# A change to a kernel

A Trainium2 kernel in Tile. Each change is traced through the code before it is run; then its result is given, and at the end why.

## The inputs

From the reference program:

~~~python
D_MODEL = 1024
BATCH = 1
SEQ = 256
DEPTH = 2
CTX_LEN = 256
GRID_W = 64
EPS = 1e-6
N_MOD = 9
D_FF = 2816
FNET_GROUPS = 4
FNET_GROUP_DIM = 128
FNET_DIM = FNET_GROUPS * FNET_GROUP_DIM
NA_HEADS = 8
NA_HEAD_DIM = 64
NA_DIM = NA_HEADS * NA_HEAD_DIM
NA_KH = 8
NA_KW = 16
AB_IN_DIM = FNET_DIM + 3 * NA_DIM
AB_OUT_DIM = FNET_DIM + NA_DIM
MLA_HEADS = 8
MLA_NOPE = 128
MLA_ROPE = 64
MLA_V = 128
MLA_Q_RANK = 384
MLA_KV_RANK = 128
MLA_IN_DIM = MLA_Q_RANK + MLA_KV_RANK + MLA_ROPE
ROPE_BASE = 10000.0
Q_BLOCK = 128
N_EVEN = (DEPTH + 1) // 2
N_ODD = DEPTH // 2
DEPTH_2 = 1
ATTN_GROUPS = ((128, 1), (512, 4), (2048, 16))
N_ATTN_GROUPS = 3
HEADS_PER_GROUP = 8
HEAD_DIM_A = 64
ATTN_GROUP_WIDTH = HEADS_PER_GROUP * HEAD_DIM_A
ATTN_QKV_WIDTH = N_ATTN_GROUPS * ATTN_GROUP_WIDTH
DN_HEADS = 8
DN_HEAD_DIM = 128
DN_WIDTH = DN_HEADS * DN_HEAD_DIM
CONV_WIDTH = 4
CHUNK = 64
N_EXPERT_GROUPS = 4
EXPERTS_PER_GROUP = 4
N_EXPERTS = N_EXPERT_GROUPS * EXPERTS_PER_GROUP
def setup_inputs(seed=0):
    out = dict(first_inputs(seed))
    for name, value in second_inputs(seed + 1).items():
        if name != "x":
            out[name + "_2"] = value
    return out
def setup_inputs(seed=0):
    import zlib
    import numpy as np
    out = dict(_drawn_inputs(seed))
    spreads = {}
    factors = {'norm_g': 3.672,
     'ab_rpb': 8.0,
     'mla_g_q': 8.0,
     'mla_g_kv': 8.0,
     'q_norm_2': 5.176,
     'k_norm_2': 8.0,
     'dn_out_norm_2': 2.88,
     'b_router_group_2': 5.364,
     'b_router_expert_2': 8.0,
     'norm_ple_2': 18.278}
    for name, (base, spread) in spreads.items():
        noise = np.random.default_rng([zlib.crc32(name.encode()), seed]).standard_normal(out[name].shape)
        drawn = base * np.exp(spread * noise) if base else spread * noise
        out[name] = __import__('jax').numpy.asarray(drawn.astype(out[name].dtype))
    for name, factor in factors.items():
        out[name] = (out[name] * factor).astype(out[name].dtype)
    return out
~~~

## The kernel

This version passes the check below. Parts that the changes do not touch are left out, as marked.

~~~python
import math
from contextlib import ExitStack
import numpy as np
import concourse.bass as bass
import concourse.tile as tile
from concourse import mybir
from concourse._compat import with_exitstack
F32 = mybir.dt.float32
F32R = mybir.dt.float32r
AF = mybir.ActivationFunctionType
ALU = mybir.AluOpType
AX = mybir.AxisListType
PSUM = bass.MemoryType.PSUM
D = 1024
KD = 8
S = 256
EPS = 1e-6
# ... lines 18 to 30 left out
    off, arrays, at = {}, [], 0
# ... lines 32 to 37 left out
def _constants():
# ... lines 39 to 42 left out
    base = _pack(dict(ident=np.eye(128), ones=np.ones((128, 128)), sel=sel))
# ... lines 44 to 69 left out
    triu = (i[:, None] <= i[None]).astype(np.float32)
    late = np.where(i[:, None] <= i[None], 0, NEG)
    levels = []
    for lv in range(7):
        b = 1 << lv
        levels.append((i[:, None] // (2 * b) == i[None] // (2 * b)) & ((i[:, None] // b) % 2 == 0) & ((i[None] // b) % 2 == 1))
    pick1, pick2 = np.zeros((2, 128, 96))
# ... lines 77 to 83 stand in the diff
CONST = _constants()
def _cols(a):
    return np.asarray(a, np.float32).reshape(-1, 128).T
def _rows(a):
    return np.broadcast_to(np.asarray(a, np.float32).reshape(1, -1), (128, np.size(a)))
def layout(i):
    conv = np.asarray(i["conv_w_2"])[0].reshape(4, 24, 128).transpose(2, 1, 0).reshape(128, 96)
# ... lines 91 to 106 left out
    out = {"vecs": vecs, "bias": b, "xt": xt, "pt": np.asarray(i["p_2"])[0, 0].T,
# ... lines 108 to 130 left out
class Stream:
    RAW = 3
    PARTS = 6
    HALF = 1024
# ... lines 135 to 149 left out
    def _source(self, i, e=0):
        name, idx, k0, kn, c0, cn = self.order[i][:6]
        src = self.tensors[name]
        for j in idx:
            src = src[j]
        if self.order[i][-1] == "pair":
            src = src[k0 + e]
            k0 = 0
        return src[k0 * 128:(k0 + kn) * 128, :].rearrange("(k p) c -> p k c", p=128), kn, c0, cn
    def _load(self, i, e):
        rows, kn, c0, cn = self._source(i, e)
# ... lines 161 to 163 left out
        if kind is None or kind == "pair":
            nc.sync.dma_start(out=t[:, 0:kn * cn].rearrange("p (k c) -> p k c", k=kn), in_=rows[:, :, c0:c0 + cn])
        elif kind == "twice":
            v = t[:, 0:2 * kn * cn].rearrange("p (k r c) -> p k r c", k=kn, r=2)
            for r in range(2):
                nc.sync.dma_start(out=v[:, :, r, :], in_=rows[:, :, c0:c0 + cn])
        else:
            h0, hn, d0, dn = kind
            v = t[:, 0:kn * hn * dn].rearrange("p (k h d) -> p k h d", k=kn, h=hn)
            for k in range(kn):
                nc.sync.dma_start(out=v[:, k], in_=rows[:, k, :].rearrange("p (h d) -> p h d", d=192)[:, h0:h0 + hn, d0:d0 + dn])
# ... lines 175 to 187 left out
        per = max(1, self.HALF // cn)
        return cn, per, [(k, min(per, kn - k)) for k in range(0, kn, per)]
    def _split(self, i, u, eng):
        cn, per, units = self._units(i)
        k, n = units[u][0] * cn, units[u][1] * cn
        if eng is None and u in self.aside:
            eng = self.nc.gpsimd
        self.parts.setdefault(i, []).append(self.split(self.raw[i, 0][:, k:k + n], n, eng))
    def split(self, r, n, eng=None):
        hi, lo = [self.pool.tile([128, self.HALF], F32R, tag=t, bufs=self.PARTS, name=t) for t in ("hi", "lo")]
        self.nc.scalar.copy(hi[:, 0:n], r)
        (eng or self.nc.vector).tensor_tensor(out=lo[:, 0:n], in0=r, in1=hi[:, 0:n].bitcast(F32), op=ALU.subtract)
        return hi, lo
    def _whole(self, i, e):
        place = self.wide[i, e]
        if place != "r":
            rows, kn, c0, cn = self._source(i, e)
            n = {"h": 1, "p": 2, "s": 4, "x": 4}[place]
            t = []
            for h in range(n):
                if place == "p":
                    t.append(self.pool.tile([128, self.HALF], F32, tag=("hi", "lo")[h], bufs=self.PARTS, name="whole"))
# ... lines 210 to 213 left out
                self.nc.sync.dma_start(out=t[h].rearrange("p (k c) -> p k c", c=min(w, cn)),
                                       in_=rows[:, k:k + max(1, w // cn), c0 + c:c0 + c + min(w, cn)])
# ... lines 216 to 246 left out
    def take(self, *key, held=0):
# ... lines 248 to 261 left out
        cn, per, units = self._units(i)
        halves = self.parts.pop(i)
        assert len(halves) == len(units)
        def part(k, c, w=128):
            hi, lo = halves[k // per]
            o = (k % per) * cn + c
            return hi[:, o:o + w], lo[:, o:o + w]
# ... lines 269 to 273 left out
    def add(self, gen, after=None):
# ... lines 275 to 310 left out
class Build:
    def __init__(self, ctx, tc, t, out, orders, stop=None):
        self.ctx, self.tc, self.t, self.out, self.stop = ctx, tc, t, out, stop
        self.nc = nc = tc.nc
        self.V, self.A, self.G, self.P = nc.vector, nc.scalar, nc.gpsimd, nc.tensor
        self.keep = ctx.enter_context(tc.tile_pool(name="keep", bufs=1))
# ... lines 317 to 326 left out
    def t1(self, shape, tag, bufs=2, dt=F32):
        return self.tmp.tile(shape, dt, tag=tag, bufs=bufs, name=tag)
# ... lines 329 to 331 left out
        self.A.dma_start(out=c, in_=self.t["k_" + name])
# ... lines 333 to 340 left out
    def dot(self, o, lhsT, rhs, start=True, stop=True, **k):
        self.P.matmul(o, lhsT, rhs, start=start, stop=stop, **k)
    def tt(self, out, a, b, op, eng=None):
        (eng or self.V).tensor_tensor(out=out, in0=a, in1=b, op=op)
# ... lines 345 to 351 left out
        self.V.scalar_tensor_tensor(out=out, in0=a, scalar=s, in1=b, op0=op0, op1=op1)
# ... lines 353 to 357 left out
    def act(self, out, a, f, **k):
        self.A.activation(out=out, in_=a, func=f, **k)
    def split(self, hi, lo, src, bias=None):
# ... lines 361 to 379 left out
    def ada_first(self, pool, halves, raws):
# ... lines 381 to 391 left out
        def fetch():
            rows = pool.tile([128, 512], F32, tag="rows", bufs=1, name="rows")
# ... lines 394 to 418 left out
    def ada(self, pool, l, ms, streams, pace):
# ... lines 420 to 428 left out
        def fold(acc):
            f = pool.tile([128, 512], F32, tag="fold", bufs=1, name="fold")
            half = slice(0, 64), slice(64, 128)
# ... lines 432 to 436 left out
        def reduce(m, n, f):
# ... lines 438 to 441 left out
            if len(streams) == 2:
                red = self.mods[:, at, :, 4 * n:4 * n + 4].rearrange("p s k -> p k s")
                bias = self.vec("ada_b", at * 8 + 4 * n, 4).unsqueeze(2).to_broadcast([128, 4, 2])
            else:
                red = self.mods[:, at, streams[0], :].rearrange("p (n k) -> p k n", n=2)
                bias = self.vec("ada_b", at * 8, 8).rearrange("p (n k) -> p k n", n=2)
# ... lines 448 to 480 left out
    def squares(self, acc, k, src, scale=None, last=3):
# ... lines 482 to 496 left out
        self.V.reciprocal(out=r, in_=r)
# ... lines 498 to 542 left out
        def after(d, s=None):
# ... lines 544 to 555 left out
        n.after, n.start, n.first = after, start, first
# ... lines 557 to 562 left out
        n.both = lambda k: (n.h[0][:, k, :], n.h[1][:, k, :])
# ... lines 564 to 575 left out
    def add_to_x(self, o, d, s, gate):
        for i in BOTH if s is None else (s,):
            c = slice(i * 256, i * 256 + 256)
            src = o[:, c] if s is None else o
            self.stt(self.xs[i][:, d], src, gate[:, i, d:d + 1], self.xs[i][:, d], ALU.mult, ALU.add)
    def outputs(self, take, kn, act, gate, nxt, both, k_at=0):
# ... lines 582 to 615 left out
    def ffn(self, l, j, nm, streams, nxt):
        both = len(streams) == 2
# ... lines 618 to 628 left out
        with self.tc.tile_pool(name="ffn", bufs=1) as ap:
# ... lines 630 to 632 left out
            def act(g, u, h, lo, pair=False):
                sg = ap.tile([128, 512], F32, tag="sg", bufs=2, name="sg")
                self.act(sg, g, AF.Silu)
                self.mul(sg, sg, u)
                self.split(h, lo, sg.rearrange("p (b n) -> p b n", b=2) if pair else sg)
# ... lines 638 to 691 left out
    def softmax(self, s, p, scale=1.0):
        mx = self.t1([128, 1], "mx", 4)
        self.V.tensor_reduce(out=mx, in_=s, axis=AX.X, op=ALU.max, negate=True)
# ... lines 695 to 697 left out
        self.act(p, s, AF.Exp, bias=mx, scale=scale, accum_out=sm)
        rc = self.t1([128, 1], "rc", 4)
        self.V.reciprocal(out=rc, in_=sm)
# ... lines 701 to 730 left out
    def start(self, s):
# ... lines 732 to 739 left out
        self.A.dma_start(out=self.x, in_=xv[:, :, 0:256])
        self.ident, self.ones = self.kb("ident"), self.kb("ones")
        self.eps = self.keep.tile([128, 1], F32, name="eps")
# ... lines 743 to 756 left out
    def first_block(self):
        with self.tc.tile_pool(name="ada0", bufs=1) as pool:
# ... lines 759 to 804 left out
    def fourier_na(self, nm, nxt):
        with self.tc.tile_pool(name="mix", bufs=1) as mp:
# ... lines 807 to 852 left out
            def attend(hb, st):
                nk, k0 = (4, 0) if st == 0 else (2, 256)
                bias = {}
                def load_bias(h):
                    if st == 0:
                        bias[h] = mp.tile([128, 2, S], F32, tag="bias", bufs=2, name="bias")
# ... lines 859 to 868 left out
                def apply(h, pt):
# ... lines 870 to 873 left out
                    c = slice(st * 256, st * 256 + 256)
# ... lines 875 to 883 left out
            def fourier():
                for g in range(4):
                    for st in BOTH:
# ... lines 887 to 891 left out
                        self.A.copy(z, o.rearrange("p (b c) -> p b c", b=2))
# ... lines 893 to 899 left out
            def second(st, g, z):
# ... lines 901 to 905 left out
                c = slice(st * 256, st * 256 + 256)
# ... lines 907 to 927 left out
    def mla(self, nm, nxt):
        with self.tc.tile_pool(name="mla", bufs=1) as mp:
# ... lines 930 to 938 left out
            def rope(v):
# ... lines 940 to 942 left out
                a = self.t1([128, 256], "y", 3)
# ... lines 944 to 946 left out
            def norm_q():
                yield 0, 800
                r = yield from self.rstd(acc_q, 256, 384)
                for b in range(3):
                    self.stt(cq[:, b, :], cq[:, b, :], self.vec("g_q", b), r, ALU.mult, ALU.mult)
# ... lines 952 to 954 left out
            def norm_kv(s):
                c = slice(256 * s, 256 * s + 256)
                yield 0, 800
                r = yield from self.rstd(acc_k[:, c], 256, 128)
                self.stt(ckv[:, c], ckv[:, c], self.vec("g_kv"), r, ALU.mult, ALU.mult)
# ... lines 960 to 964 left out
            for b in range(2):
                self.A.copy(cq[:, b, :], o[b])
# ... lines 967 to 970 left out
            self.A.copy(cq[:, 2, :], o[0])
            self.squares(acc_q, 2, cq[:, 2, :])
            gq = self.side.add(norm_q())
            self.A.copy(ckv[:, 0:256], o[1])
# ... lines 975 to 979 left out
            self.A.copy(kr[:, 0:256], o[0])
            o = self.lanes(self.mm())
            self.main(self.project(w1, 1, 8, nm.get(1), 256, o, b_at=1))
            self.A.copy(ckv[:, 256:512], o[0])
# ... lines 984 to 987 left out
            self.A.copy(kr[:, 256:512], o[0])
# ... lines 989 to 996 left out
            for b in range(2):
                self.A.copy(qr[:, 2 * b:2 * b + 2, :], o[b].rearrange("p (b n) -> p b n", b=2))
# ... lines 999 to 1001 left out
            for i in range(2):
# ... lines 1003 to 1005 left out
                for b in range(2):
                    self.A.copy(qn[:, 4 * i + 2 * b:4 * i + 2 * b + 2, :], o[b].rearrange("p (b n) -> p b n", b=2))
# ... lines 1008 to 1011 left out
            for b in range(8):
                o = self.mm()
                self.dot3(o, w(0, b * 128), (kh, kl), True, True)
                (self.A.copy if b % 2 else self.V.tensor_copy)(kn[:, b, :], o)
                self.side.advance(640)
            w = self.W.take("mla_w_uv", (0,), 0, 1, 0, D)
            for c in range(2):
                for b in range(4):
                    o = self.mm()
                    ts = slice(b * 128, b * 128 + 128)
                    self.dot3(o, (kh[:, ts], kl[:, ts]), w(0, c * 512, 512), True, True)
                    (self.A.copy if b % 2 else self.V.tensor_copy)(vt[:, b, c * 512:c * 512 + 512], o)
# ... lines 1024 to 1026 left out
            scale = 192 ** -0.5
            def heads(hs, i, ps):
                def scores(h, qb, p):
                    r = slice(64 * (h % 2), 64 * (h % 2) + 64)
                    qs = slice(qb * 128, qb * 128 + 128)
# ... lines 1032 to 1034 left out
                    self.softmax(s, p, scale)
# ... lines 1036 to 1047 left out
            self.outputs(lambda d, held: self.W.take("mla_w_o", (0,), 0, 8, d * 128, 256, held=held), 8,
                         lambda k: (oh[:, k, :], ol[:, k, :]), lambda: self.mods[:, 14], nxt, False)
    def second_block(self):
        with self.tc.tile_pool(name="two", bufs=1) as tp:
            self.tp = tp
            self.k2 = self.load_const(tp, "two")
            self.w_route = tp.tile([128, KD, 20], F32, name="w_route")
# ... lines 1055 to 1063 stand in the diff
            self.h2 = h2
            tags = {"s": "s2", "x": "x4", "h": "h2l"}
            bufs = {"s": self.NS, "x": 4, "h": 1}
            self.W.spare = lambda n: tp.tile([128, 512 if n in "sx" else 2048], F32, tag=tags[n], bufs=bufs[n], name="whole")
            self.mixer2()
            if self.stopped("mix2"):
                return
# ... lines 1071 to 1076 left out
    def h2_tiles(self):
        self.h2t = [self.tp.tile([128, KD, 256], F32R, tag=n, bufs=1, name=n) for n in ("h2h", "h2l")]
    def last_squares(self, d):
        xd = self.x[:, d]
        self.squares(self.acc1[:, 0:256], d, xd, last=KD - 2)
        self.squares(self.acc2[:, 0:256], d, xd, scale=self.vec("final_g", d), last=KD - 2)
    def raw_h(self, gain, between=()):
        lo = [self.slotr("rl") for _ in range(4)]
        hi = [self.pair(F32R) for _ in range(4)]
        for k in range(KD):
            xk = self.x[:, k]
            h = hi[k // 2][:, k % 2, :]
            self.act(h, xk, AF.Identity, scale=gain(k))
            self.stt(lo[k // 2][:, k % 2, :], xk, gain(k), h.bitcast(F32), ALU.mult, ALU.subtract)
            for f in between[k:k + 1]:
                f()
        return lambda k: (hi[k // 2][:, k % 2, :], lo[k // 2][:, k % 2, :])
# ... lines 1094 to 1098 left out
    def fill_h(self, gain, r):
        hh, hl = self.h2t
        ys = {}
        for k in range(KD + 1):
            if k < KD:
                ys[k] = self.t1([128, 256], "y", 3)
                self.stt(ys[k], self.x[:, k], gain(k), r, ALU.mult, ALU.mult)
# ... lines 1106 to 1109 left out
    def double_norm(self, gg, box):
        self.h2n = 0
        eps2 = self.t1([128, 1], "eps2", 1)
        self.V.memset(eps2, EPS * EPS)
        yield 0, 1500
        self.stt(self.acc2[:, 0:256], self.acc1[:, 0:256], EPS, self.acc2[:, 0:256], ALU.mult, ALU.add)
# ... lines 1116 to 1120 left out
        r = self.t1([128, 512], "rstd")
        r2, r1 = r[:, 0:256], r[:, 256:512]
        self.act(r2, o[:, 0:256], AF.Sqrt, scale=1.0 / D, bias=eps2)
        self.V.reciprocal(out=r2, in_=r2)
        box.append(r2)
        self.act(r1, o[:, 256:512], AF.Sqrt, scale=1.0 / D, bias=self.eps)
# ... lines 1127 to 1129 left out
        self.V.reciprocal(out=r1, in_=r1)
        for k in range(KD):
            xk = self.x[:, k]
            self.stt(xk, xk, self.vec("final_g", k), r1, ALU.mult, ALU.mult)
            yield 0, 1200
    NS = 26
    def slot(self, name):
        return self.tp.tile([128, 512], F32, tag="s2", bufs=self.NS, name=name)
    def slot2(self, name):
        return self.slot(name).rearrange("p (b n) -> p b n", b=2)
    def pair(self, dt=F32):
        return self.tp.tile([128, 2, 256], dt, tag="xc", bufs=4, name="xc")
    def slotr(self, name):
        return self.tp.tile([128, 2, 256], F32R, tag="s2", bufs=self.NS, name=name)
    def pick(self, name, i):
        return self.k2(name)[:, 31 - i:95 - i]
    def columns(self, rows, n, factor=None):
        t = self.t1([128, 256], "y", 3)[0:n]
        if factor is None:
            self.A.copy(t, rows)
        else:
            self.mul(t, rows, factor)
        yield 0, 900
        o = self.bg()
        for b in range(2):
# ... lines 1155 to 1172 stand in the diff
        self.main(self.project(w, 2, 8, h or self.h2, 256, self.lanes(o)))
        return o.rearrange("p (b n) -> p b n", b=2) if whole else self.lanes(o)
    def mixer2(self):
        tp = self.tp
        gg = self.t1([128, KD], "gg", 1)
        self.mul(gg, self.vec("final_g", 0, 8), self.vec("norm_mix", 0, 8))
        raw = self.raw_h(lambda k: gg[:, k:k + 1], [lambda: None] * 3 + [lambda: self.last_squares(6), lambda: self.last_squares(7)])
        r = []
        norm = self.side.add(self.double_norm(gg, r))
        self.oa = [[tp.tile([128, 2, 256], F32R, tag="x4", bufs=4, name="oa") for _ in range(2)] for _ in range(2)]
# ... lines 1183 to 1189 left out
        self.W.aside = ()
        self.merge()
    def attn_half(self, hq, raw_h, r):
        rows = self.bg("rows")
        raw = {}
        sums = []
# ... lines 1196 to 1203 stand in the diff
            for g in range(3):
                t = raw[qk, g] = self.slot2("qk")
                sq = self.slot2("sq")
                if hq == qk == 0:
                    o = self.cols2(g * 512, raw_h, True)
                    self.side.until(lambda: r)
                    self.mul(t, o, r[0].unsqueeze(1).to_broadcast([128, 2, 256]))
                    self.act(sq, t, AF.Square)
                else:
                    o = self.cols2(qk * 1536 + g * 512 + hq * 256)
                    for b in range(2):
                        self.A.copy(t[:, b, :], o[b])
                        self.act(sq[:, b, :], t[:, b, :], AF.Square)
                prev = self.side.add(row_sums(sq, qk * 6 + g * 2), after=prev)
# ... lines 1218 to 1220 left out
        norm = self.side.add(self.qk_norm(rows, raw, hat), after=prev)
        def place(g, t):
            yield 0, 500
            x = self.bg("vx")
            for b in range(2):
                for f in range(2):
                    self.P.transpose(x[:, (2 * b + f) * 128:(2 * b + f + 1) * 128], t[:, f, b * 128:b * 128 + 128], self.ident)
            yield 430, 300
            for b in range(2):
                xb = x[:, b * 256:b * 256 + 256]
                if g == 0:
                    self.A.copy(vv[b][:, 0:256], xb)
                elif g == 1:
                    self.A.copy(vx[b][0:64, 0, :], xb[0:64])
                    self.A.copy(vx[b][64:128, 1, :], xb[64:128])
                else:
                    self.A.copy(vx[b][64:128, 0, :], xb[0:64])
                    self.A.copy(vx[b][0:64, 1, :], xb[64:128])
        placed = None
        for g in range(3):
            o = self.cols2(3072 + g * 512 + hq * 256)
            t = self.slot2("v0")
            for b in range(2):
                self.A.copy(t[:, b, :].rearrange("p (r j) -> p j r", r=4), o[b].rearrange("p (j r) -> p j r", r=4))
            placed = self.side.add(place(g, t), after=placed)
        self.side.finish(norm, placed)
        for hb in range(2):
# ... lines 1248 to 1255 stand in the diff
        for qk in range(2):
            for g in range(3):
# ... lines 1258 to 1264 stand in the diff
                    yield 107, 300
    def attend2(self, hq, hb, hat, vv, vx):
        mask = self.k2("amask").rearrange("p (b n) -> p b n", b=2)
        def scores(hs, qb, p):
            r = slice(64 * hs, 64 * hs + 64)
            s = self.bg("s")
            qs = slice(qb * 128, qb * 128 + 128)
            self.dot(s[:, 0:256], hat[0, 0][r, hb, qs], hat[1, 0][r, hb, :])
            for c in range(2):
                cs = slice(qb * 128 + c * 64, qb * 128 + c * 64 + 64)
# ... lines 1275 to 1279 left out
        def apply(hs, pt):
            r = slice(64 * hs, 64 * hs + 64)
            hc = slice((2 * hb + hs) * 64, (2 * hb + hs) * 64 + 64)
            ov = self.bg("ov")
            for qb in range(2):
# ... lines 1285 to 1287 left out
                for c in range(2):
                    cs = slice(qb * 128 + 64 * c, qb * 128 + 64 * c + 64)
# ... lines 1290 to 1293 left out
        return self.attention([(hs, qb) for hs in range(2) for qb in range(2)], scores, apply,
                              lambda: self.tp.tile([128, 3, 256], F32, tag="pt2", bufs=2, name="pt"),
                              lambda: self.slot("p")[:, 0:384], 3, self.bg, (860, 320, 1290, 3000))
    def beta_alpha(self):
# ... lines 1298 to 1303 left out
        t = lambda n: self.tp.tile([128, 2, 8], F32, name=n)
        self.beta, self.gcum, self.bexp, self.g = t("beta"), t("gcum"), t("bexp"), t("g")
        tmps = [t(n) for n in ("sy", "sa", "se", "ss", "sz")]
        ea = self.tp.tile([128, 8], F32, name="ea")
        self.side.add(self.decays(o[0:16, 0:256], tmps, ea))
    def decays(self, rows, tmps, ea):
        y, a, e, s, z = tmps
        g = self.g
        ov = yield from self.columns(rows, 16)
        self.act(self.beta, ov[:, :, 0:8], AF.Sigmoid)
        self.add(y, ov[:, :, 8:16], self.vec("dt_bias", 0, 8).unsqueeze(1).to_broadcast([128, 2, 8]))
        self.stt(a, y, -1.0, y, ALU.mult, ALU.min)
# ... lines 1316 to 1319 left out
        self.V.reciprocal(out=s, in_=s)
# ... lines 1321 to 1323 left out
        self.ts(a, z, 1.0 / (2 * n + 1), ALU.mult, 1.0 / (2 * n - 1), ALU.add)
# ... lines 1325 to 1331 left out
        self.stt(a, a, 2.0, y, ALU.mult, ALU.add)
        self.stt(g, a, -1.0, ea.unsqueeze(1).to_broadcast([128, 2, 8]), ALU.mult, ALU.mult)
        yield 0, 1000
        o = self.bg()
        for ch in range(2):
            self.dot(o[:, ch * 8:ch * 8 + 8], self.k2("triu"), g[:, ch, :])
        self.V.tensor_copy(self.gcum, o[:, 0:16].rearrange("p (c h) -> p c h", c=2))
        self.act(self.bexp, self.gcum, AF.Exp)
        self.stt(self.bexp, self.bexp, -1.0, self.beta, ALU.mult, ALU.mult)
        self.done.add("decays")
        yield 860, 500
    def conv_silu(self, o, blk, y):
        w = lambda j: self.vec("conv", blk * 4 + j)
        self.ts(y, o, w(3), ALU.mult)
        for j in (2, 1, 0):
            d = 3 - j
            self.stt(y[:, d:256], o[:, 0:256 - d], w(j), y[:, d:256], ALU.mult, ALU.add)
        self.act(y, y, AF.Silu)
    def delta_half(self, hq):
        t = {}
        st = [dict(), dict()]
# ... lines 1353 to 1360 stand in the diff
            t[name] = []
            rows = self.bg("rows") if name != "v" else None
            for i in range(2):
                blk = part * 8 + hq * 4 + 2 * i
                o = self.cols2(4608 + blk * 128)
                y = self.slot2(name)
                t[name].append(y)
                for b in range(2):
                    self.conv_silu(o[b], blk + b, y[:, b, :])
                if rows is not None:
                    sq = self.slot2("sq")
                    self.act(sq, y, AF.Square)
                    last = self.side.add(row_sums(rows, sq, i), after=last)
            if name != "v":
                last = self.side.add(self.l2(rows, t[name], 128.0 if name == "q" else 1.0, (name, hq)), after=last)
            if name == "k":
                for ch in range(2):
                    self.side.add(self.delta_inverse(hq, ch, t, st[ch]))
        for i in range(2):
            o = self.cols2(7680 + (4 * hq + 2 * i) * 128)
            self.z.append(self.pair())
            for b in range(2):
# ... lines 1383 to 1404 stand in the diff
        yield 0, 300
    def h4(self, t):
        return t.rearrange("p (h n) -> p h n", h=4)
    @staticmethod
    def part(tiles, j, ch):
        return tiles[j // 2][:, j % 2, ch * 128:ch * 128 + 128]
    def delta_inverse(self, hq, ch, t, st):
        H = range(4)
        P, V, A, G, h4, part = self.P, self.V, self.A, self.G, self.h4, self.part
        hd = lambda j: 4 * hq + j
        blk = lambda t, j: t[:, j * 128:j * 128 + 128]
# ... lines 1416 to 1418 left out
        for j in H:
            self.dot(blk(gb, j), self.g[:, ch, hd(j):hd(j) + 1].to_broadcast([128, 128]), self.k2("triu"))
        dt = self.slot("dt")
        for j in H:
            self.stt(blk(dt, j), blk(gb, j), self.gcum[:, ch, hd(j):hd(j) + 1], self.k2("late"), ALU.subtract, ALU.min)
        self.act(dt, dt, AF.Exp)
        st["dt"] = dt
        if ch == 0:
            tl = self.tp.tile([128, 4], F32, tag="tail", bufs=2, name="tail")
# ... lines 1428 to 1434 left out
        for j in H:
            self.dot(blk(kk, j), part(k, j, ch), part(k, j, ch))
        yield 1700, 1500
        bb = self.bg("bb")
        for j in H:
            self.dot(blk(bb, j), self.beta[:, ch, hd(j):hd(j) + 1].to_broadcast([128, 128]), self.ident)
        at = self.slot("A")
        self.mul(at, dt, bb)
        self.mul(at, at, kk)
        lev = self.k2("levels").rearrange("p (l n) -> p l n", l=7)
        lm = lambda i: lev[:, i, :].unsqueeze(1).to_broadcast([128, 4, 128])
        tt = self.slot("TT")
        self.mul(h4(tt), h4(at), lm(0))
        self.sub(h4(tt), self.ident.unsqueeze(1).to_broadcast([128, 4, 128]), h4(tt))
        def masked(l):
            m = self.slot("M")
            G.tensor_tensor(out=h4(m), in0=h4(at), in1=lm(l), op=ALU.mult)
# ... lines 1452 to 1454 left out
        for l in range(1, 7):
            o = self.bg()
            for j in H:
                P.transpose(blk(o, j), blk(tt, j), self.ident)
            T = self.slot("T")
            A.copy(T, o)
            yield 430, 900
            o = self.bg("z")
            for j in H:
                self.dot(blk(o, j), blk(m, j), blk(T, j))
            z = self.slot("Z")
            A.copy(z, o)
# ... lines 1467 to 1470 left out
            for j in H:
                self.dot(blk(o, j), blk(z, j), blk(tt, j))
# ... lines 1473 to 1475 left out
    def delta_out(self, hq, t, st):
        H = range(4)
        P, V, A, h4, part = self.P, self.V, self.A, self.h4, self.part
        blk = lambda t, j: t[:, j * 128:j * 128 + 128]
# ... lines 1480 to 1483 left out
        for ch in range(2):
            o = self.bg()
            for j in H:
                P.transpose(blk(o, j), part(v, j, ch), self.ident)
            s = h4(self.slot("vb"))
            for j in H:
                A.mul(s[:, j, :], blk(o, j), col(self.beta, ch, j))
# ... lines 1491 to 1494 left out
        for j in H:
            P.transpose(blk(o, j), part(k, j, 0), self.ident)
        kt = h4(self.slot("kt"))
        for j in H:
            A.mul(kt[:, j, :], blk(o, j), st[0]["tail"][:, j:j + 1])
        yield 430, 600
        for ch in range(2):
            qk = self.bg("qk")
            for j in H:
                self.dot(blk(qk, j), part(k, j, ch), part(q, j, ch))
            self.mul(st[ch]["dt"], st[ch]["dt"], qk)
# ... lines 1506 to 1508 left out
        for j in H:
            self.mul(blk(qd, j), blk(qd, j), part(q, j, 1))
        qd = h4(qd)
        yield from self.wait(lambda: "tt" in st[0])
        def four(name, lhs, rhs, evict=None):
            o = self.bg()
            for j in H:
                self.dot(blk(o, j), lhs(j), rhs(j))
            if evict is None:
                s = h4(self.slot(name))
                A.copy(s, h4(o))
# ... lines 1520 to 1525 left out
        def resid(o):
            for j in H:
                self.stt(vb[1][:, j, :], o[:, j, :], col(self.bexp, 1, j), vb[1][:, j, :], ALU.mult, ALU.add)
# ... lines 1529 to 1533 left out
        ot, sqs = [], []
        for i in range(2):
# ... lines 1536 to 1539 left out
                self.dot(o[:, b * 256 + 128:b * 256 + 256], s1[:, j, :], qd[:, j, :], True, False)
                self.dot(o[:, b * 256 + 128:b * 256 + 256], new1[:, j, :], st[1]["at"][:, j, :], False, True)
            ot.append(self.slot2("ot"))
            A.copy(ot[i], o.rearrange("p (b n) -> p b n", b=2))
            sqs.append(self.slot2("sq"))
            self.act(sqs[i], ot[i], AF.Square)
            yield 1280, 0
# ... lines 1547 to 1563 stand in the diff
            yield 215, 600
    def merge(self):
        pairs = lambda n, name: [(self.slotr(name), self.slotr(name)) for _ in range(n)]
        at = lambda ps: lambda k: (ps[k // 2][0][:, k % 2, :], ps[k // 2][1][:, k % 2, :])
        pa, gb, tp = [], [], self.tp
        for d in range(0, KD, 2):
            o = self.cols2(8720 + d * 128)
# ... lines 1571 to 1585 left out
        bp, mp = pairs(4, "bp"), []
        for k in range(0, KD, 2):
            self.split(bp[k // 2][0], bp[k // 2][1], self.z[k // 2])
        for d in range(0, KD, 2):
# ... lines 1590 to 1595 left out
            mp += pairs(1, "mp")
            self.split(mp[-1][0], mp[-1][1], sg)
        self.acc3 = self.acc()
        sq = lambda d: [self.squares(self.acc3[:, 0:256], k, self.x[:, k], last=KD - 2) for k in (d, d + 1)]
        for d in range(0, KD, 2):
            w = self.W.take("w_out_2", (0,), 0, 8, d * 128, 256)
            if d:
                sq(d - 2)
# ... lines 1604 to 1608 left out
        self.late_squares = lambda: sq(KD - 2)
    def route(self, lg):
        V = self.V
        t = lambda n, *w: self.tp.tile([128, 2, *w], F32, name=n)
        wide = lambda a, *w: a.unsqueeze(3).to_broadcast([128, 2, *w])
        rank, chosen = t("rank", 5, 4), t("chosen", 4, 4)
        over, same = [self.t1([128, 256], "yp", 2)[:, 0:160] for _ in range(2)]
        flat = lambda a: a.rearrange("p b g e -> p (b g) e")
        pairs = lambda a: a.rearrange("p (g i j) -> p g i j", i=4, j=4)
        this, other = flat(lg).unsqueeze(3).to_broadcast([128, 10, 4, 4]), flat(lg).unsqueeze(2).to_broadcast([128, 10, 4, 4])
        self.tt(pairs(over), other, this, ALU.is_gt)
        self.tt(pairs(same), other, this, ALU.is_equal)
        earlier = self.k2("earlier").rearrange("p (i j) -> p i j", i=4).unsqueeze(1).to_broadcast([128, 10, 4, 4])
        self.mul(pairs(same), pairs(same), earlier)
        self.add(over, over, same)
        V.tensor_reduce(out=flat(rank), in_=pairs(over), axis=AX.X, op=ALU.add)
# ... lines 1625 to 1627 left out
        yield chosen, V.scalar_tensor_tensor(out=chosen, in0=rank[:, :, 1:5, :], scalar=2.0, in1=fg, op0=ALU.is_lt, op1=ALU.mult).ins
        m, m2, s2, f1, f2 = t("m", 5), t("m2", 4), t("second", 4, 4), t("f1", 4, 4), t("f2", 4, 4)
        V.tensor_reduce(out=m, in_=lg, axis=AX.X, op=ALU.max)
        self.ts(f1, rank[:, :, 1:5, :], 0.0, ALU.is_equal)
        self.ts(f2, rank[:, :, 1:5, :], 1.0, ALU.is_equal)
        self.stt(s2, f1, NEG, lg[:, :, 1:5, :], ALU.mult, ALU.add)
        V.tensor_reduce(out=m2, in_=s2, axis=AX.X, op=ALU.max)
        comb = t("comb", 12, 4)
        V.memset(comb[:, :, 4:8, :], 0.0)
        e, den, w1, w2 = t("e", 8), t("den", 1), t("w1", 4), t("w2", 4)
        self.tt(e[:, :, 0:4], lg[:, :, 0, :], m[:, :, 0:1].to_broadcast([128, 2, 4]), ALU.subtract)
        self.sub(e[:, :, 4:8], m2, m[:, :, 1:5])
        self.act(e, e, AF.Exp)
        V.tensor_reduce(out=den, in_=e[:, :, 0:4], axis=AX.X, op=ALU.add)
        self.ts(w1, e[:, :, 4:8], 1.0, ALU.add)
        self.mul(w1, w1, den.to_broadcast([128, 2, 4]))
        V.reciprocal(out=w1, in_=w1)
# ... lines 1645 to 1652 left out
    def weights(self, comb, n):
        x = self.bg()
        for tb in range(2):
            self.P.transpose(x[0:48, tb * 128:tb * 128 + 128], comb[:, tb].rearrange("p g e -> p (g e)"), self.ident)
        rr = self.rows(x[0:48, 0:256], 48)
        yield 215, 1000
        cb = []
# ... lines 1660 to 1666 stand in the diff
        return lambda e: cb[e // 2][:, e % 2, :].unsqueeze(1).to_broadcast([128, 2, 256])
    def places(self, chosen):
        V = self.V
        at = self.tp.tile([128, 2, 16], F32, name="at")
        chosen = chosen.rearrange("p b g e -> p b (g e)")
        o = self.bg()
        self.dot(o[:, 0:16], self.k2("triu"), chosen[:, 0])
        self.dot(o[:, 16:32], self.k2("triu"), chosen[:, 1], True, False)
# ... lines 1675 to 1677 left out
        for g in range(4):
            p = self.slotr("put")
            for b in range(2):
                self.tt(p[:, b, :].rearrange("p (e s) -> p e s", e=4), self.k2("places").unsqueeze(1).to_broadcast([128, 4, CAP]),
                        at[:, b, 4 * g:4 * g + 4].unsqueeze(2).to_broadcast([128, 4, CAP]), ALU.is_equal)
            yield p
        most = self.tp.tile([128, 1], F32, name="most")
        V.tensor_reduce(out=most, in_=at.rearrange("p b e -> p (b e)"), axis=AX.X, op=ALU.max)
        top, number = self.tp.tile([1, 1], F32, name="top"), self.tp.tile([1, 1], mybir.dt.int32, name="number")
        o = self.bg()
        self.P.transpose(o[0:1, 0:128], most, self.ident)
        V.tensor_reduce(out=top, in_=o[0:1, 0:128], axis=AX.X, op=ALU.max)
        V.tensor_copy(number, top)
# ... lines 1691 to 1693 left out
    def expert_up(self, e, h, r=None):
# ... lines 1695 to 1699 left out
        if r is not None:
            self.side.until(lambda: r)
            wide = r[0].unsqueeze(1).to_broadcast([128, 2, 256])
# ... lines 1703 to 1724 left out
    def ple_values(self):
        pr, h, l = self.slot2("pr"), self.slotr("ph"), self.slotr("pl")
        self.G.dma_start(out=pr, in_=self.t["pt"].rearrange("(k p) n -> p k n", p=128))
# ... lines 1728 to 1731 left out
        for d in range(0, KD, 2):
# ... lines 1733 to 1737 left out
            self.A.copy(self.pe[-1], o.rearrange("p (b n) -> p b n", b=2))
            yield
    def experts(self):
        tp, P, A = self.tp, self.P, self.A
# ... lines 1742 to 1744 left out
        for k in range(KD):
            if k % 2 == 0:
                xg.append(self.pair())
            self.act(xg[-1][:, k % 2], self.x[:, k], AF.Identity, scale=self.vec("norm_ffn", k))
# ... lines 1749 to 1752 left out
        r = tp.tile([128, 2], F32, name="r_tok")
        for k in range(KD):
            if k == 6:
                for b in range(2):
                    self.dot(o2[:, b:b + 1], self.acc3[:, b * 128:b * 128 + 128], self.ones[:, 0:1], b == 0, skip_group_check=True)
                self.act(r, o2[:, 0:2], AF.Sqrt, scale=1.0 / D, bias=self.eps)
                self.V.reciprocal(out=r, in_=r)
# ... lines 1760 to 1762 left out
        lg = tp.tile([128, 2, 5, 4], F32, name="lg")
        for b in range(2):
            self.stt(lg[:, b].rearrange("p g e -> p (g e)"), o[:, b * 20:b * 20 + 20], r[:, b:b + 1], self.vec("b_route", 0, 20),
                     ALU.mult, ALU.add)
# ... lines 1767 to 1769 left out
        for c in range(2):
            for b in range(2):
                o = self.mm()
                for k in range(4):
                    P.transpose(o[:, k * 128:k * 128 + 128], xg_at(4 * c + k, b), self.ident)
                hi, lo = [tp.tile([128, 512], F32R, tag="s2", bufs=self.NS, name="ht") for _ in range(2)]
                self.act(hi, o, AF.Identity, scale=r[:, b:b + 1])
                with self.tc.issue_after(last):
                    self.stt(lo, o, r[:, b:b + 1], hi.bitcast(F32), ALU.mult, ALU.subtract)
                ht[0][b][c], ht[1][b][c] = hi, lo
# ... lines 1780 to 1790 left out
        def gather(g):
            got[g] = tp.tile([128, KD, 256], F32, tag=("h2h", "h2l")[g % 2], bufs=1, name="got")
            for k in range(0, KD, 2):
# ... lines 1794 to 1800 left out
                (self.V.tensor_copy if k % 4 else A.copy)(got[g][:, k:k + 2, :], o.rearrange("p (j n) -> p j n", j=2))
        st = [{} for _ in range(8)]
        at_q = lambda q: (q // 2, (q % 2) * 128)
        def back_of(q):
            g, c0 = at_q(q)
            pw = self.t1([128, 256], "sq", 4).rearrange("p (b s) -> p b s", b=2)
            for b in range(2):
                self.G.tensor_tensor(out=pw[:, b].rearrange("p (e s) -> p e s", e=2),
                                     in0=put[g][:, b, c0:c0 + 128].bitcast(F32).rearrange("p (e s) -> p e s", e=2),
                                     in1=flat[:, b, 2 * q:2 * q + 2].unsqueeze(2).to_broadcast([128, 2, CAP]), op=ALU.mult)
            x = self.mm()
            for b in range(2):
                P.transpose(x[:, b * 128:b * 128 + 128], pw[:, b], self.ident)
            st[q]["ws"] = ws = tp.tile([128, 1], F32, tag="ws", bufs=2, name="ws")
            self.V.tensor_reduce(out=ws, in_=x[:, 0:256], axis=AX.X, op=ALU.add)
            st[q]["back"] = back = tp.tile([128, 256], F32R, tag=("back", "pt2")[q // 2 % 2], bufs=2, name="back")
# ... lines 1817 to 1828 left out
        def act(q):
            st[q]["t"] = t = self.t1([128, 256], "y", 3)
            o = st[q].pop("o")
            self.act(t, o[:, 0:256], AF.Silu)
            self.stt(t, t, st[q].pop("ws"), o[:, 256:512], ALU.mult, ALU.mult)
        def turn(q):
            x, t = self.mm(), st[q].pop("t")
            for f in range(2):
                P.transpose(x[:, f * 128:f * 128 + 128], t[:, f * 128:f * 128 + 128], self.ident)
            st[q]["th"] = self.t1([128, 256], "y", 3)
            A.copy(st[q]["th"], x[:, 0:256])
# ... lines 1840 to 1934 left out
    def all(self):
        with self.tc.tile_pool(name="hp", bufs=1) as self.hp:
# ... lines 1937 to 1962 left out
~~~

## The check

Each version is built for the chip and then run in the instruction-level simulator with its race detector on. The run must end, and the outputs must be finite and agree with the reference within bounds. A version can fail by a data race, a semaphore race, a deadlock, NaN or inf, wrong values, a read of memory that it has not written, or a refusal by the build. The simulator fills memory that was never written with NaN and refuses most reads of bytes that still belong to an earlier tile. Tile gives a tile its slot at its first write; tiles of one tag take their slots in the order in which the code first writes them, while other ready work may be reordered; a deadlock over slots is found when the kernel is built. The race detector takes semaphore waits and drains, with what follows from them, as order. Queue order serves between TensorE's matmuls and transposes, except in the row-tile case below; on another engine it does not order a compute instruction's write after an earlier compute instruction's read, whatever the distance. It also counts as data races, when nothing orders them, two engines on one PSUM bank and 32-partition quadrant, reads included; two matmuls from different row tiles of one tiling mode into one bank and quadrant; and two Pool instructions in which different Q7 cores both read or both write the same 16 partitions, the cores being counted from each operand's start partition. A wait on an engine's compute instruction covers its earlier compute instructions. Most reads of SBUF or PSUM bytes last written under another tensor's name are refused, padding included.

## Change 1, to the kernel above

~~~diff
--- before.py
+++ after.py
@@ -77,7 +77,7 @@
     pick1[:, [31, 63]] = 1
     pick2[0:64, [31, 63]] = 1
     pick2[64:128, [32, 64]] = 1
-    rsc = np.tile(np.repeat([[1.0, 64 * EPS], [1.0 / 64, EPS]], (12, 20), 0), (4, 1))
+    rsc = np.tile(np.repeat([[1.0, 64 * EPS], [1.0 / 64, EPS]], (6, 26), 0), (4, 1))
     places = np.tile(np.arange(1, CAP + 1), (128, 1))
     two = _pack(dict(amask=amask, triu=triu, places=places, earlier=np.tile(np.tril(np.ones((4, 4)), -1).reshape(1, 16), (128, 1)), late=late, levels=np.stack(levels, 1), pick2=pick2, pick1=pick1, rsc=rsc))
     return dict(base=base, mix=mix, mla=mla, two=two)
@@ -1055,9 +1055,11 @@
             self.A.dma_start(out=self.w_route, in_=self.t["w_route"])
             self.h2_tiles()
             self.h2n = KD
-            self.pairs = tp.tile([64, 32], F32R, name="pairs")
-            for i in (0, 32):
-                self.A.copy(self.pairs[i:i + 32, :], self.ident[i:i + 32, i:i + 32])
+            self.pairs = tp.tile([128, 64], F32R, name="pairs")
+            for i in range(0, 128, 32):
+                for j in range(0, 64, 32):
+                    at = i if i // 64 == j // 32 else (i + 64) % 128
+                    self.A.copy(self.pairs[i:i + 32, j:j + 32], self.ident[i:i + 32, at:at + 32])
             def h2(k):
                 self.side.until(lambda: self.h2n > k)
                 return tuple(t[:, k, :] for t in self.h2t)
@@ -1155,18 +1157,22 @@
             self.P.transpose(o[:, b * n:b * n + n], t[:, b * 128:b * 128 + 128], self.ident[0:n, 0:n])
         yield 107, 300
         return o[:, 0:2 * n].rearrange("p (b n) -> p b n", b=2)
-    def rows(self, src, n=64):
+    def rows(self, src, n=128):
         rr = self.slotr("rr")[0:n, 0, :]
         self.A.copy(rr, src)
-        self.V.tensor_tensor(out=rr[32:n], in0=src[32:n], in1=rr[32:n].bitcast(F32), op=ALU.subtract)
+        for at in range(0, n, 64):
+            lo = slice(at + 32, min(at + 64, n))
+            self.V.tensor_tensor(out=rr[lo], in0=src[lo], in1=rr[lo].bitcast(F32), op=ALU.subtract)
         return rr
-    def spread(self, o, rr, i, n=64):
+    def spread(self, o, rr, i, b=0, n=128):
+        i += 32 * b
         self.dot(o, self.pairs[0:n, i:i + 1].to_broadcast([n, 128]), rr)
-    def spread2(self, o, rr, i):
+    def spread2(self, o, rr, i, b):
         r = self.tp.tile([128, 128], F32R, tag="rb", bufs=3, name="rb")
-        self.G.tensor_copy(out=r[0:64, :].rearrange("p (w c) -> p w c", w=2),
-                           in_=self.pairs[:, i:i + 2].bitcast(F32).unsqueeze(2).to_broadcast([64, 2, 64]))
-        self.dot(o, r[0:64, :], rr)
+        i += 32 * b
+        self.G.tensor_copy(out=r.rearrange("p (w c) -> p w c", w=2),
+                           in_=self.pairs[:, i:i + 2].bitcast(F32).unsqueeze(2).to_broadcast([128, 2, 64]))
+        self.dot(o, r, rr)
     def cols2(self, c0, h=None, whole=False):
         w = self.W.take("w_in_2", (0,), 0, 8, c0, 256)
         o = self.mm()
@@ -1196,8 +1202,7 @@
         def row_sums(sq, blk):
             yield 0, 900
             for b in range(2):
-                self.dot(rows[0:64, 0:256], self.pick("pick2", 2 * (blk + b)), sq[:, b, :],
-                         blk + b == 0, blk + b == 11)
+                self.dot(rows[64 * b:64 * b + 64, 0:256], self.pick("pick2", blk), sq[:, b, :], blk == 0, blk == 10)
             yield 860, 0
         prev = None
         for qk in range(2):
@@ -1248,8 +1253,8 @@
             self.side.add(self.attend2(hq, hb, hat, vv, vx))
     def qk_norm(self, rows, raw, hat):
         yield 0, 300
-        rr = self.t1([128, 256], "y", 3)[0:64]
-        self.act(rr, rows[0:64, 0:256], AF.Sqrt, scale=self.k2("rsc")[0:64, 0:1], bias=self.k2("rsc")[0:64, 1:2])
+        rr = self.t1([128, 256], "y", 3)
+        self.act(rr, rows[:, 0:256], AF.Sqrt, scale=self.k2("rsc")[:, 0:1], bias=self.k2("rsc")[:, 1:2])
         self.V.reciprocal(out=rr, in_=rr)
         rr = self.rows(rr)
         yield 0, 3400
@@ -1258,7 +1263,7 @@
                 t = hat[qk, g] = self.slot2("hat")
                 for b in range(2):
                     o = self.bg()
-                    self.spread2(o[:, 0:256], rr, 2 * (qk * 6 + g * 2 + b))
+                    self.spread2(o[:, 0:256], rr, qk * 6 + g * 2, b)
                     self.stt(t[:, b, :].rearrange("p (r j) -> p j r", r=4),
                              raw[qk, g][:, b, :].rearrange("p (j r) -> p j r", r=4), self.vec("k_norm" if qk else "q_norm"),
                              o[:, 0:256].rearrange("p (j r) -> p j r", r=4), ALU.mult, ALU.mult)
@@ -1353,8 +1358,7 @@
         def row_sums(rows, sq, i):
             yield 0, 900
             for b in range(2):
-                j = 2 * i + b
-                self.dot(rows[0:64, 0:256], self.pick("pick1", j), sq[:, b, :], j == 0, j == 3)
+                self.dot(rows[64 * b:64 * b + 64, 0:256], self.pick("pick1", i), sq[:, b, :], i == 0, i == 1)
             yield 860, 0
         last = None
         for name, part in (("k", 1), ("q", 0), ("v", 2)):
@@ -1383,22 +1387,22 @@
                 self.act(self.z[2 * hq + i][:, b, :], o[b], AF.Silu)
         self.side.add(self.delta_out(hq, t, st))
     def l2(self, rows, tiles, mult, flag):
-        rr = self.t1([128, 256], "y", 3)[0:64]
+        rr = self.t1([128, 256], "y", 3)
         if mult == 1.0:
-            bias = self.eps[0:64]
+            bias = self.eps
         else:
             e = self.t1([128, 1], "e128", 1)
             self.V.memset(e, mult * EPS)
-            bias = e[0:64]
+            bias = e
         yield 0, 300
-        self.act(rr, rows[0:64, 0:256], AF.Sqrt, scale=mult, bias=bias)
+        self.act(rr, rows[:, 0:256], AF.Sqrt, scale=mult, bias=bias)
         self.V.reciprocal(out=rr, in_=rr)
         rr = self.rows(rr)
         yield 0, 3400
         for i in range(2):
             o = self.bg()
             for b in range(2):
-                self.spread(o[:, 256 * b:256 * b + 256], rr, 2 * i + b)
+                self.spread(o[:, 256 * b:256 * b + 256], rr, i, b)
             self.mul(tiles[i], tiles[i], o.rearrange("p (b n) -> p b n", b=2))
             yield 215, 400
         self.done.add(flag)
@@ -1547,17 +1551,18 @@
         yield 0, 1000
         rows = self.bg("rows")
         for j in H:
-            self.dot(rows[0:64, 0:256], self.pick("pick1", j), sqs[j // 2][:, j % 2, :], j == 0, j == 3)
+            at = 64 * (j % 2)
+            self.dot(rows[at:at + 64, 0:256], self.pick("pick1", j // 2), sqs[j // 2][:, j % 2, :], j < 2, j > 1)
         yield 1700, 300
-        rr = self.t1([128, 256], "y", 3)[0:64]
-        self.act(rr, rows[0:64, 0:256], AF.Sqrt, scale=1.0 / 128, bias=self.eps[0:64])
+        rr = self.t1([128, 256], "y", 3)
+        self.act(rr, rows[:, 0:256], AF.Sqrt, scale=1.0 / 128, bias=self.eps)
         V.reciprocal(out=rr, in_=rr)
         rr = self.rows(rr)
         yield 0, 3400
         for i in range(2):
             o = self.bg()
             for b in range(2):
-                self.spread(o[:, 256 * b:256 * b + 256], rr, 2 * i + b)
+                self.spread(o[:, 256 * b:256 * b + 256], rr, i, b)
             self.stt(ot[i], ot[i], self.vec("dn_norm"), o.rearrange("p (b n) -> p b n", b=2), ALU.mult, ALU.mult)
             z = self.z[2 * hq + i]
             self.mul(z, z, ot[i])
@@ -1660,7 +1665,7 @@
         for e in range(0, n, 2):
             o = self.bg("cb")
             for b in range(2):
-                self.spread(o[:, b * 256:b * 256 + 256], rr, e + b, 48)
+                self.spread(o[:, b * 256:b * 256 + 256], rr, e + b, n=48)
             cb.append(self.slot2("cb"))
             self.A.copy(cb[-1], o.rearrange("p (b n) -> p b n", b=2))
             yield 215, 100
~~~

### Trace

**Step 1. Hunks.**
1. `rsc`: repeat counts (12, 20) become (6, 26); shape stays [128, 2].
2. `pairs`: [64, 32] becomes [128, 64] F32R, eight ScalarE copies from `ident`.
3. `rows`: default n=128, one VectorE subtract per 64 partitions. `spread`, `spread2`: new `b`, column `i + 32*b`, contraction over 128 partitions; the GpSimd copy fills all of `rb`.
4. `attn_half.row_sums`: output `rows[64b:64b+64]`, pick index `blk`, start `blk == 0`, stop `blk == 10`.
5. `qk_norm`: 128 partitions of `rows`, `rsc`, tag `y`.
6. `spread2` called with `qk*6 + g*2, b`.
7. `delta_half.row_sums`: output halves by b, pick index `i`.
8. `l2`: 128 partitions, `spread(…, i, b)`.
9. `delta_out`: halves by `j % 2`, flags `j < 2`, `j > 1`.
10. `weights`: 48 passed as `n=48`.

**Step 2. Contents of `pairs`.** `at = i if i // 64 == j // 32 else (i + 64) % 128`.
- i=0: j=0 gives at=0, identity block; j=32 gives at=64, zero block.
- i=32: j=0 gives at=32, identity; j=32 gives at=96, zero.
- i=64: j=0 gives at=0, zero; j=32 gives at=64, identity.
- i=96: j=0 gives at=32, zero; j=32 gives at=96, identity.

All eight blocks are written under the name `pairs`, each with source and destination on the same partitions. Column c<32 has ones at partitions c and c+32; column 32+c at 64+c and 96+c. The tile grows from 128 to 256 bytes a partition, too little for a sum.

**Step 3. Where each sum lands.** `pick` slices `[:, 31 - i:95 - i]`, 64 columns. For `pick1`, ones at 31 and 63 become output rows i and 32+i. For `pick2`, input partitions 0:64 go to rows i and 32+i, partitions 64:128 to rows i+1 and 33+i.

`blk = qk*6 + g*2` runs 0, 2, 4 (q), then 6, 8, 10 (k). With `blk` as the pick index, half b holds q sums in rows 64b+0..5 and k sums in 64b+6..11, with copies at +32. The last slice is `[21:85]`, inside 96 columns.

Does `rsc` follow? Per 32 rows, the first 6 get (1, 64·EPS) and the other 26 get (1/64, EPS), tiled four times over 128 rows. Before, q held 6 blocks × 2 = 12 rows; now 6 per half. The count 6 agrees with the q rows in each of the four quadrants.

**Step 4. Two accumulation groups in one bank.** The issue order in `attn_half` is blk=0 b=0 (start, partitions 0:64), blk=0 b=1 (start, 64:128), blk=2 b=0, and so on to blk=10 with stop on both. `after=prev` chains the generators, and the Trainium skill, "TensorE: Matmul & The Clock Gate", states that matmuls start and end in program order.

Does the second start clear the bits of the first group? The Trainium skill, "PSUM — Partial Sum Buffer", states that a first matmul clears the bank only on the quadrants it writes, and that groups in different quadrants are independent; its warning concerns groups sharing a quadrant. b=0 writes quadrants 0 and 1, b=1 writes 2 and 3. The partial sums survive.

`delta_half`: i=0 starts both halves, i=1 stops both. `delta_out`: j=0 (at 0, pick 0, start), j=1 (at 64, pick 0, start), j=2 (at 0, pick 1, stop), j=3 (at 64, pick 1, stop). Each half gets one start, and it comes first.

**Step 5. Row-tile race?** Both operands of these matmuls span partitions 0:128 (`k2` slices and `sq[:, b, :]`), so there is a single row tile. Only the column position differs, 0 or 64, which is a legal output start. The quadrants are disjoint and queue order serves. `spread` now contracts over 128 partitions starting at 0; with `n=48` it also starts at 0. No second row tile appears.

**Step 6. Reads of `rows[:, 0:256]`.** Each matmul has 64 stationary columns, so it writes all 64 output partitions, zeros included. Two halves cover 128 partitions under the name `rows` before the Sqrt. Rows with no sum give sqrt(bias): bias is EPS or 128·EPS, both positive, so the reciprocal is finite (1000 for EPS). The zeros of `pairs` therefore multiply finite values. `self.eps` and `e128` are [128, 1]; `self.V.memset(e, …)` covers all of `e`. The fill of `eps` is left out; the printed `self.act(r1, o[:, 256:512], …, bias=self.eps)` reads all 128 partitions of it earlier, in `double_norm`, so they are written.

**Step 7. `rows(src)` with n=128.** The ScalarE copy writes the rounded value on 128 partitions. at=0 gives `lo` = 32:64; at=64 gives 96:128. Each subtract has both inputs and the output on one 32-partition quadrant, so the hang condition of two inputs in different quadrants is not met. The two subtracts are neighbours on VectorE and touch disjoint partitions; each follows the copy through the tracked tile `rr`. The result is hi at c and 64+c, lo at 32+c and 96+c, which matches the ones of step 2.

With n=48: `range(0, 48, 64)` is [0] and `lo` = 32:48, the former slice. `pairs[0:48, e+b]` lies in columns below 32 for 16 experts, where partitions 0:64 have the old contents. The keyword keeps 48 out of `b`.

**Step 8. `spread` and `spread2` indices.** In `l2`, i=0 b=0 reads column 0 (rows 0, 32); i=1 b=1 reads column 33 (rows 65, 97). The sum for `sq[:, 1, :]` of tile 1 went to half 1, rows 1 and 33, that is 65 and 97. They agree, and `delta_out` has j = 2i+b, the same map.

In `qk_norm`, qk=0 g=0 b=0 reads columns 0:2. qk=0 g=2 b=1 reads 36:38, rows 68 and 69, written by blk=4 b=1. qk=1 g=2 b=1 reads 42:44, rows 74 and 75, inside 64 columns. Stationary columns 0:64 copy the first, 64:128 the second, so output partitions 64:128 get the sum over input partitions 64:128, as `pick2` placed it.

**Step 9. The GpSimd copy.** Input and output are SBUF and both start at partition 0 over 128 partitions. Core k handles partitions 16k..16k+15 in every `spread2` copy, so no two cores meet on one group. The other printed Pool instructions (`masked`, the `split` subtract) also start at 0. `r` is fully written before `self.dot(o, r, rr)` reads it. The tag `rb`, bufs=3, keeps its shape and order; slots of `y` and `s2` are taken as before.

**Step 10. Forecast.** No step led to a fault. The riskiest new access is the start matmul into `rows[64:128, 0:256]` while the group on `rows[0:64]` is open in the same bank. The slice `rows[64 * b:64 * b + 64, 0:256]` closes it, since it keeps the two groups on separate quadrants, each with its own start. The printed lines point to a pass.

Verdict before the run: it passes the check (chance of passing: 82 in 100).

### Result

The version passed the check.

## Why change 1 passed

A near version failed with a data race:

~~~text
PsumBankConflict: PSUM bank conflict (core 0): PE WRITE(bg_16425) and the earlier PE WRITE(bg_16425) both use PSUM bank 2, partitions 0-31, and nothing orders them: the earlier instruction is PE instruction #10243 and engine PE is only synchronized with PE instructions through #10196. PSUM collision: two Tensor Engine matmuls from different row tiles (stationary operands at SBUF partitions 0 and 64, tiling mode 64x128) write the same PSUM bank quadrant (partitions 0-127 and 0-127) without ordering. The PE array runs different row tiles of one tiling mode concurrently; on trn2 this is NRT error 1004 (PSUM_COLLISION) at 4 or more fp32 columns per matmul and silently wrong sums at 1-2 columns.
[cut]
~~~

From that version to this one:

~~~diff
--- before.py
+++ after.py
@@ -1056,7 +1056,9 @@
             self.h2_tiles()
             self.h2n = KD
-            self.pairs = tp.tile([128, 32], F32R, name="pairs")
+            self.pairs = tp.tile([128, 64], F32R, name="pairs")
             for i in range(0, 128, 32):
-                self.A.copy(self.pairs[i:i + 32, :], self.ident[i:i + 32, i:i + 32])
+                for j in range(0, 64, 32):
+                    at = i if i // 64 == j // 32 else (i + 64) % 128
+                    self.A.copy(self.pairs[i:i + 32, j:j + 32], self.ident[i:i + 32, at:at + 32])
             def h2(k):
                 self.side.until(lambda: self.h2n > k)
@@ -1163,13 +1165,13 @@
             self.V.tensor_tensor(out=rr[lo], in0=src[lo], in1=rr[lo].bitcast(F32), op=ALU.subtract)
         return rr
-    def spread(self, o, rr, i, b=0, n=64):
-        half = slice(64 * b, 64 * b + n)
-        self.dot(o, self.pairs[half, i:i + 1].to_broadcast([n, 128]), rr[half])
+    def spread(self, o, rr, i, b=0, n=128):
+        i += 32 * b
+        self.dot(o, self.pairs[0:n, i:i + 1].to_broadcast([n, 128]), rr)
     def spread2(self, o, rr, i, b):
         r = self.tp.tile([128, 128], F32R, tag="rb", bufs=3, name="rb")
-        half = slice(64 * b, 64 * b + 64)
-        self.G.tensor_copy(out=r[half, :].rearrange("p (w c) -> p w c", w=2),
-                           in_=self.pairs[half, i:i + 2].bitcast(F32).unsqueeze(2).to_broadcast([64, 2, 64]))
-        self.dot(o, r[half, :], rr[half])
+        i += 32 * b
+        self.G.tensor_copy(out=r.rearrange("p (w c) -> p w c", w=2),
+                           in_=self.pairs[:, i:i + 2].bitcast(F32).unsqueeze(2).to_broadcast([128, 2, 64]))
+        self.dot(o, r, rr)
     def cols2(self, c0, h=None, whole=False):
         w = self.W.take("w_in_2", (0,), 0, 8, c0, 256)
~~~

Two places could break. The first is the `rows` bank, which now holds two open groups. `rows[64 * b:64 * b + 64, 0:256]` puts them on quadrants 0-1 and 2-3, each with its own start. The Trainium skill, "PSUM — Partial Sum Buffer", states that a start clears bits only on the quadrants it writes.

The second is `spread`, whose b=0 and b=1 matmuls write `o[:, 256 * b:256 * b + 256]`, one bank, partitions 0-127. The near version sliced both operands with `half = slice(64 * b, 64 * b + n)`, so stationary operands started at partitions 0 and 64: the two 64x128 row tiles of the message. The check and the message state the rule: TensorE queue order does not hold across row tiles of one tiling mode writing one bank and quadrant. Both writes carry the name `bg_16425`; the pair is likely a `spread` loop, as in `l2`, since `spread2` takes a new `self.bg()` per b.

Here `self.pairs[0:n, i:i + 1]` with n=128 and the whole `rr` start at partition 0: one row tile, so queue order serves. `i += 32 * b` selects the half through the zero blocks of the [128, 64] `pairs`, and those zeros meet finite reciprocals. The earlier kernel was protected the same way, with every operand on `0:n`. Behaviour on a chip: not run.

The trace in hindsight. Step 5 decided it: "`spread` now contracts over 128 partitions starting at 0", so no second row tile exists; steps 2, 4 and 8 closed the values. Step 10 ranked the two `rows` groups as the riskiest access, while the near version failed at the spread matmuls, and no step spelled out that b=0 and b=1 of `spread` share one bank. Step 6 rested on the left-out fill of `eps`, step 7 on 16 experts (`n` of `weights` is not printed), step 9 on Pool instructions printed only in part; its list also missed the printed `self.G.tensor_tensor` in `back_of`, which the change does not touch. The pass settles these for the simulator only where the code ran; the caller of `weights` is not printed.

To carry over. When data is stacked in partition halves and matmuls read it back into one PSUM tile, check the start partition of each stationary operand: in one tiling mode, starts at 0 and 64 are different row tiles, and queue order does not separate their writes to one bank and quadrant.
